# A change to a kernel

A Trainium2 kernel in raw Bass. Each change is traced through the code before it is run; then its result is given, and at the end why.

## The inputs

From the reference program:

~~~python
D_MODEL = 1024
BATCH = 1
SEQ = 512
DEPTH = 1
DEC_BATCH = 8
DEC_SEQ = 8
PAST_LEN = 4096
PAGE_SIZE = 128
M_HEADS = 4
M_DK = D_MODEL // 8
M_DV = D_MODEL // M_HEADS
G_HEADS = 4
G_DK = D_MODEL // 8
G_DV = D_MODEL // G_HEADS
G_RANK = 16
G_TAU = 16.0
D_FF = 2688
CONV_W = 3
PLE_DIM = 256
CHUNK = 64
EPS = 1e-6
MQK_W = M_HEADS * M_DK
MV_W = M_HEADS * M_DV
GK_W = G_HEADS * G_DK
GV_W = G_HEADS * G_DV
IN_SIZES = [MQK_W, MQK_W, MV_W, M_HEADS, M_HEADS, MV_W,
            GK_W, GK_W, GV_W, G_RANK, GV_W,
            D_MODEL, D_MODEL]
N_IN = sum(IN_SIZES)
SPLIT_IDX = [int(v) for v in np.cumsum(IN_SIZES)[:-1]]
kernel_name = "mlstm_gla_gated_hybrid_step"
_drawn_inputs = setup_inputs
def setup_inputs(seed: int = 0) -> dict:
    key = jax.random.key(seed)
    ks = iter(jax.random.split(key, 40))
    def nrm(shape, scale):
        return jax.random.normal(next(ks), shape, jnp.float32) * scale
    def gain(shape):
        return 1.0 + nrm(shape, 0.05)
    d = {}
    d['x_prompt'] = nrm((BATCH, SEQ, D_MODEL), 1.0)
    d['x_sample'] = nrm((DEC_BATCH, DEC_SEQ, D_MODEL), 1.0)
    d['state_mlstm_C'] = nrm((DEPTH, DEC_BATCH, M_HEADS, M_DK, M_DV), 0.05)
    d['state_mlstm_n'] = nrm((DEPTH, DEC_BATCH, M_HEADS, M_DK), 0.5)
    d['state_mlstm_m'] = nrm((DEPTH, DEC_BATCH, M_HEADS), 1.0)
    d['state_gla_S'] = nrm((DEPTH, DEC_BATCH, G_HEADS, G_DK, G_DV), 0.1)
    d['state_ffn_conv'] = nrm((DEPTH, DEC_BATCH, CONV_W - 1, D_FF), 1.0)
    d['p_prompt'] = nrm((DEPTH, BATCH, SEQ, PLE_DIM), 1.0)
    d['p_sample'] = nrm((DEPTH, DEC_BATCH, DEC_SEQ, PLE_DIM), 1.0)
    d['norm_mix_g'] = gain((DEPTH, D_MODEL))
    d['w_in'] = nrm((DEPTH, D_MODEL, N_IN), D_MODEL ** -0.5)
    d['b_mi'] = nrm((DEPTH, M_HEADS), 0.1)
    d['b_mf'] = jnp.linspace(3.0, 6.0, M_HEADS, dtype=jnp.float32)[None, :] + nrm((DEPTH, M_HEADS), 0.1)
    d['g_mnorm'] = gain((DEPTH, MV_W))
    d['w_lr2'] = nrm((DEPTH, G_RANK, GK_W), G_RANK ** -0.5)
    d['b_lr2'] = nrm((DEPTH, GK_W), 0.1)
    d['g_gnorm'] = gain((DEPTH, GV_W))
    d['w_pa'] = nrm((DEPTH, MV_W, D_MODEL), MV_W ** -0.5)
    d['w_pb'] = nrm((DEPTH, GV_W, D_MODEL), GV_W ** -0.5)
    d['w_o'] = nrm((DEPTH, D_MODEL, D_MODEL), 0.5 * D_MODEL ** -0.5)
    d['norm_ffn_g'] = gain((DEPTH, D_MODEL))
    d['w_up'] = nrm((DEPTH, D_MODEL, 2 * D_FF), D_MODEL ** -0.5)
    d['conv_w'] = nrm((DEPTH, CONV_W, D_FF), CONV_W ** -0.5)
    d['conv_b'] = nrm((DEPTH, D_FF), 0.02)
    d['w_down'] = nrm((DEPTH, D_FF, D_MODEL), 0.5 * D_FF ** -0.5)
    d['norm_ple_g'] = gain((DEPTH, D_MODEL))
    d['w_ple_gate'] = nrm((DEPTH, D_MODEL, D_MODEL), D_MODEL ** -0.5)
    d['w_ple_proj'] = nrm((DEPTH, PLE_DIM, D_MODEL), 0.5 * PLE_DIM ** -0.5)
    d['final_norm_g'] = gain((D_MODEL,))
    return d
def setup_inputs(seed=0):
    import zlib
    import numpy as np
    out = dict(_drawn_inputs(seed))
    spreads = {}
    factors = {'g_mnorm': 7.476, 'g_gnorm': 6.989, 'conv_b': 8.0, 'norm_ple_g': 133.857}
    for name, (base, spread) in spreads.items():
        noise = np.random.default_rng([zlib.crc32(name.encode()), seed]).standard_normal(out[name].shape)
        drawn = base * np.exp(spread * noise) if base else spread * noise
        out[name] = __import__('jax').numpy.asarray(drawn.astype(out[name].dtype))
    for name, factor in factors.items():
        out[name] = (out[name] * factor).astype(out[name].dtype)
    return out
~~~

## The kernel

This version passes the check below. Parts that the changes do not touch are left out, as marked.

~~~python
from contextlib import ExitStack
import numpy as np
import concourse.bass as bass
from concourse import mybir
F32 = mybir.dt.float32
F32R = mybir.dt.float32r
I8 = mybir.dt.int8
ALU = mybir.AluOpType
ACT = mybir.ActivationFunctionType
P = 128
D = 1024
KT = D // P
TP, NB, LS = 512, 8, 8
TS = NB * LS
T = TP + TS
HALF = T // 2
EARLY = 6
H = 4
DK, DV = 128, 256
L = 128
NC = TP // L
FF = 2688
FT = FF // P
PLE = 256
PK = PLE // P
RANK = 16
TAU = 16.0
EPS = 1e-6
NY_POOL = 3
NGT = 4
WARM_PRODUCTS = 15
IDLE_PRODUCTS = 7
V_BY_VECTOR = {"mv": (1, 3), "gv": (0, 1, 3)}
UW = 2048
NORM_MIX, NORM_M, NORM_G, NORM_FFN, NORM_PLE, NORM_OUT = range(6)
PROMPT_LEVELS = [64, 32, 16, 8, 4, 2, 1]
SAMPLE_LEVELS = [4, 2, 1]
ZMO, ZGG, ZGA, ZGB = 0, 8, 16, 24
def chunk_span(c):
    return (c * L, L) if c < NC else (TP, TS)
def plan():
# ... lines 42 to 48 left out
    sched = [("norm_in",)]
    def lo(u):
        if u >= 1 and u + 1 < len(units) and units[u + 1] != ("pgate", 4):
            sched.append(("lo", u + 1))
    def unit(kind, i, after=None, before=()):
        u = at[(kind, i)]
        sched.append(("unit", u))
        late = {"mv": 1, "gv": 1, "up": -1, "down": -1, "pproj": 4, "pgate": -1}.get(kind, 0)
        halves = kind == "pgate" and u + 1 < len(units) and units[u + 1] != ("pgate", 4)
        if late < 0 and kind != "pgate":
            lo(u)
        sched.extend(before)
        for n in range(2 if kind == "pgate" else len(tiles_of(kind, i))):
            sched.append(("tile", u, n))
            if halves and n == 0:
                sched.append(("lo_half", u + 1, 0))
            ahead = n == late and (kind, i) in (("gb", 3), ("pa", 3))
            if ahead:
                lo(u)
            sched.extend((after or {}).get(n, ()))
            if n == late and not ahead:
                lo(u)
    def units_of(kind, n, after):
        for i in range(n):
            unit(kind, i, {0: after.get(2 * i, ()), 1: after.get(2 * i + 1, ())})
# ... lines 74 to 86 left out
    def lpre(c, g):
        return [("lsub", c, g), ("lmul", c, g)]
    def gpre(c):
        return [("gpre", c), ("lsub", c, 0), ("gmul", c), ("lmul", c, 0)]
# ... lines 91 to 112 left out
    units_of("pb", 4, {})
    units_of("wo", 4, {})
    for i in range(FT):
        unit("up", i, before=(("rsum", 1), ("rspread", 1)) if i == 0 else ())
    for i in range(2 * KT):
        unit("down", i)
    unit("pproj", 0, {KT - 2: [("rsum", 2)]}, )
    out = {11: [("rsum", 3)], 13: [("rspread", 3), ("yout", 0)], 14: [("yout", 1), ("yout", 2)],
           15: [("yout", n) for n in range(3, 5)]}
    for i in range(4):
        unit("pgate", i, {n: out.get(2 * i + n, ()) for n in range(2)}, before=(("rspread", 2),) if i == 0 else ())
    for i in (2, 3):
        for n in (2, 3):
            g = 2 * i + n + 2
# ... lines 127 to 129 left out
            sched.append(("split", at[("pgate", 4)]))
    for i in (4, 5):
        unit("pgate", i, {n: out.get(2 * i + 4 + n, ()) for n in range(2)}, before=(("rroot", 3),) if i == 4 else ())
    sched += [("rsum", 4), ("rspread", 4)]
    return units, sched
MID = {("mq", 1, 0): {4: ("rspread", 0)},
       ("up", 0, 0): {KT - 1: ("rsum", 1)}, ("up", 0, 1): {4: ("rspread", 1)},
       ("pgate", 0, 0): {KT: ("rspread", 2)}}
SPANS = [(2 * L, T), (0, 2 * L)]
X_PIECES = [(0, 1), (1, 2), (2, 4), (4, 6), (6, 8)]
SECOND_HALF = {1: 1, 3: 2, 5: 3, 13: 5}
PLE_ORDER = [(0, n) for n in range(KT)] + [(1, (n + 4) % KT) for n in range(KT)]
def chunks_of(n):
    return {3: (2, 3, 4), 4: (0, 1)}.get(n, tuple(range(NC + 1)))
def levels_of(c, g):
    return (PROMPT_LEVELS if c < NC else SAMPLE_LEVELS)[2 * g:2 * g + 2]
# ... lines 146 to 156 left out
                                       4: (12, 13), 5: (14, 15)}[i]]
    return [(kind, 2 * i), (kind, 2 * i + 1)]
def aux_jobs(stage):
    if stage[0] in ("rsum", "gkt"):
        return 1 + (stage[0] == "gkt")
    if stage[0] in ("rspread", "bt", "la", "misc"):
        return 1 if stage == ("rspread", 3) else 2
    if stage[0] == "rows":
        return 3 if stage[1] == 3 else 0
    if stage[0] == "m1":
        return 4
    if stage[0] in ("m2", "gout"):
        return 2 * H
    if stage[0] == "lev":
        return len(levels_of(*stage[1:]))
    if stage[0] in ("hout", "hk"):
        return 1 if stage[0] == "hout" else 4
    return 0
def build(nc, ins, outs):
    units, sched = plan()
    tile_at, job_at, nt, nj = {}, {}, 0, 0
    bank_of, use_of, bank0 = [], [], 0
# ... lines 179 to 186 left out
        job_at[s] = nj
# ... lines 188 to 194 left out
    zs = nc.dram_tensor("gate_scratch", [32, P, T], F32).ap()
    hs = nc.dram_tensor("residual_scratch", [KT, P, T], F32).ap()
    with ExitStack() as ctx:
        base = 16512
        where = [base]
        def at(name, shape, dt, offset):
            return nc.alloc_sbuf_tensor_at(name, shape, dt, offset=offset)
        def put(name, shape, dt=F32):
            n = int(np.prod(shape[1:])) * (1 if dt == I8 else 4)
            t = at(name, shape, dt, where[0])
            where[0] += (n + 31) // 32 * 32
            return t
        ident = put("ident", [P, P])
        ones = put("ones", [P, P])
        cmask = put("cmask", [P, 8, P // 2], I8)
        NMASK = where[0]
# ... lines 211 to 223 left out
        CONVST = where[0]
        convst = put("convst", [P, FT, NB, 2])
        stat = put("stat", [P, 3, NC + 1])
        wraw = put("wraw", [P, 2, UW])
        whi = put("whi", [P, 2, UW], F32R)
        wlo = put("wlo", [P, 2, UW], F32R)
        X = where[0]
# ... lines 231 to 233 left out
        VM = X + 36864
        vm = at("vm", [P, NC + 1, H, DV + 1], F32, VM)
        xT = at("xT", fm, F32, VM)
        VG = VM + 20576
# ... lines 238 to 245 left out
        QM = VG + 20480
# ... lines 247 to 258 left out
        QG = QM + 18432
# ... lines 260 to 266 left out
        ST = QG + 18432
        st = [at(f"st{i}", [P, NB, DV + 1], F32, ST + 8224 * i) for i in range(2)]
        gst = at("gst", [P, 2, H, DV], F32, ST + 8224)
        acc0 = at("acc0", [P, T], F32, ST)
        sq = at("sq", [P, 2, T], F32, ST + 2304)
# ... lines 272 to 278 left out
        QB = G0 + 8192
# ... lines 280 to 285 left out
        MK = QB + 6400 + 1056
# ... lines 287 to 290 left out
        rs = at("rs", [P, T], F32, MK + 4608)
        SM = MK + 6912
# ... lines 293 to 295 left out
        rscol = at("rscol", [P, NC + 1], F32, SM + 448)
# ... lines 297 to 300 left out
        both = [(at("both0", [P, 4, P], F32R, VG + 18432), 0), (at("both1", [P, 2, P], F32R, SM + 992), 4),
                (at("both2", [P, 2, P], F32R, CONVST), 6)]
# ... lines 303 to 316 left out
        FS = X + 36864 + 2 * FT * T * 4
        GW = 2 + TP + NB * (2 + LS)
        gbuf = at("gbuf", [P, GW], F32, FS)
        cv = at("cv", [P, GW], F32, FS + 2400)
        sg = at("sg", [P, GW], F32, FS + 4800)
        vrs = at("vrs", [P, T], F32, FS + 7200)
        af = at("af", [P, T], F32, FS + 9504)
        acc = at("acc", [P, T], F32, FS + 11808)
        sq2 = at("sq2", [P, T], F32, FS + 14112)
        rsv = at("rsv", [P, T], F32, FS + 16416)
        convout = at("convout", [P, FT, 2 + 2 * NB], F32, FS + 18720)
        sqp = [sq2, af]
# ... lines 329 to 338 left out
        ps = ctx.enter_context(nc.psum_tensor("ps", [P, 2, 2, 512], F32))
        aux = ctx.enter_context(nc.psum_tensor("aux", [P, 4, 512], F32))
        def sem(name):
            return ctx.enter_context(nc.semaphore(name))
        def sems(name, n):
            return [sem(f"{name}{i}") for i in range(n)]
# ... lines 345 to 358 left out
        aux_ready = sem("aux_ready")
        aux_free = sems("aux_free", 4)
# ... lines 361 to 363 left out
        ident_in = sem("ident_in")
# ... lines 365 to 376 left out
        ms_ready = sem("ms_ready")
        ms_root = sem("ms_root")
        rs_diag = sem("rs_diag")
        rs_ready = sem("rs_ready")
# ... lines 381 to 456 left out
        h3_sq = sem("h3_sq")
# ... lines 458 to 460 left out
        y_ready = sem("y_ready")
        y_out = sem("y_out")
        block = ctx.enter_context(nc.Block())
        def two(ap):
            return ap.rearrange("p (a b) -> p a b", a=2)
        def tile(t):
            return ps[:, t % 2, :, 0:HALF]
        def bcast(ap, n, where_):
            shape = list(ap.shape)
            return ap.unsqueeze(where_).broadcast_to(shape[:where_] + [n] + shape[where_:])
        def f32(ap):
            return ap.bitcast(F32)
        def pair_no(which, p):
            return 2 * (which == "g") + p
        ST_LOADED = [16, 80, 96, 160]
        def hm_of(x, k):
            return x[k // 4][:, k % 4, :]
        def both_of(k):
            x, k0 = both[0 if k < 4 else 1 if k < 6 else 2]
            return x[:, k - k0, :]
        def half_of(e):
            return slice(TS * e, TS * (e + 1))
        h_out_of, tn_need, copied, norms = {}, {}, 0, 0
        for s in sched:
            if s[0] in ("m2", "gout"):
                copied += H
# ... lines 487 to 493 left out
        def m1_no(c):
            return (c + 1) % (NC + 1)
        def pair_of(which):
            return (qt_s, ktok_s, att_s, kh_s, v2_s) if which == "m" else (qt, ktok, att, kh, v2)
        def xl_buffer(c, g, n):
            return (xl01[:, 0], xl01[:, 1], xl2[:, 0], xl3[:, 0])[2 * (g % 2) + n]
        @block.sync
        def _(sp):
            sp.dma_start(gains[:, :, :], ins["gains"]).then_inc(gains_in, 16)
            for u, (kind, i) in enumerate(units):
# ... lines 504 to 507 left out
                if (kind, i) == ("mv", 2):
                    sp.wait_ge(aux_ready, job_at[("rows", 3)] + 3)
                    for h in range(H):
                        for k, x in enumerate((r1, ri)):
# ... lines 512 to 521 left out
                else:
# ... lines 523 to 538 left out
                    else:
                        sp.dma_start(wraw[:, s, :], ins[src][i % 4 if kind == "pgate" else i, :, :]).then_inc(raw_in[s], 16)
            for g, (a, n) in enumerate(PLE_ORDER[:KT + NY_POOL]):
                sp.wait_ge(yp_ready if a else y_ready, g - a * KT + 1)
                lo, hi = SPANS[a]
                sp.dma_start(outs["yT"][:, n, lo:hi], yt[:, n, lo:hi]).then_inc(y_out, 16)
        NCONST = 11 * 16
        def raw_count(u):
            return 16 * (u // 2 + 1)
        def width(u):
            kind, i = units[u]
            if kind == "down":
                return 11 * P if i % 2 == 0 else 10 * P
            return UW
        def used(eng, u):
            kind, i = units[u]
            if kind == "down" and i % 2 == 0:
                eng.wait_ge(half_done, i // 2 + 1)
            else:
                eng.wait_ge(tile_ready, tiles_until[u])
        @block.gpsimd
        def _(pool):
            pool.wait_ge(rs_ready, 5)
            lo, hi = SPANS[1]
            for k, (_, n) in enumerate(PLE_ORDER[KT:KT + NY_POOL]):
                pool.wait_ge(y_pre, k + 1)
                nc.gpsimd.tensor_tensor(yt[:, n, lo:hi], yt[:, n, lo:hi], rsv[:, lo:hi], ALU.mult)\
                    .then_inc(yp_ready, 1)
        @block.tensor
        def _(pe):
            def bank(j):
                if use_of[j] > 1:
                    pe.wait_ge(aux_free[bank_of[j]], use_of[j] - 1)
                return aux[:, bank_of[j], :]
            def slot(t):
                if t >= 2:
                    pe.wait_ge(tile_free[t % 2], t // 2)
            def rsum(n):
                if n == 4:
                    for _ in range(IDLE_PRODUCTS):
                        nc.tensor.matmul(ps[:, 0, 1, 0:P], ones[:, :], ones[:, :], start=True, stop=True)
                pe.wait_ge(sq_sum, n + 1)
                src, b = acc if n else acc0, bank(job_at[("rsum", n)])
                for c in chunks_of(n):
                    t0, ln = chunk_span(c)
                    mm = nc.tensor.matmul(b[0:ln, c:c + 1], src[:, t0:t0 + ln], ones[:, 0:1], start=True, stop=n < 4)
                    if n == 4:
                        if c == 0:
                            pe.wait_ge(h3_sq, 2 * KT)
                        mm = nc.tensor.matmul(b[0:ln, c:c + 1], sqp[(2 * KT - 1) % 2][:, t0:t0 + ln], ones[:, 0:1],
                                              start=False, stop=True)
                mm.then_inc(aux_ready, 1)
            def rspread(n):
                pe.wait_ge(rs_diag, n + 1)
                j, d = job_at[("rspread", n)], vrs if n else sq[:, 1]
                if n >= 3:
                    b, (lo, hi) = bank(j), SPANS[n - 3]
                    full = min(hi, TP)
                    mm = nc.tensor.matmul(b[:, 0:full - lo], ones[:, :], d[:, lo:full], start=True, stop=True)
                    if hi > TP:
                        mm = nc.tensor.matmul(b[:, TP - lo:hi - lo], ones[0:TS, :], d[0:TS, TP:], start=True, stop=True)
                    mm.then_inc(aux_ready, 1)
                    if n == 4:
                        nc.tensor.matmul(bank(j + 1)[:, 0:full - lo], ones[:, :], d[:, lo:full], start=True, stop=True)\
                            .then_inc(aux_ready, 1)
                    return
                nc.tensor.matmul(bank(j), ones[:, :], d[:, 0:TP], start=True, stop=True).then_inc(aux_ready, 1)
                nc.tensor.matmul(bank(j + 1)[:, 0:TS], ones[0:TS, :], d[0:TS, TP:], start=True, stop=True)\
                    .then_inc(aux_ready, 1)
            def rows_of(x):
                return lambda k: x[:, k, :]
            def mid_stage(s):
                (rsum if s[0] == "rsum" else rspread)(s[1])
            def product(t, blocks, hi, lo, s, start=True, stop=True, ready=None, mid={}, low_part=None):
                for n, (col, k) in enumerate(blocks):
                    if n in mid:
                        mid_stage(mid[n])
                    if ready:
                        for q, before in ready:
                            pe.wait_ge(q, before + k + 1)
                    first, last = start and n == 0, stop and n == len(blocks) - 1
                    wh, wl = whi[:, s, col:col + P], wlo[:, s, col:col + P]
# ... lines 621 to 638 left out
            def span_product(t, place, s, low_part, ready=None, mid={}):
                (lo, hi), m = SPANS[place[0]], place[1] % 2
                out = ps[:, t % 2, 0, 0:hi - lo]
                if low_part is None:
                    for k in range(KT):
                        for q, before in ready or ():
                            pe.wait_ge(q, before + k + 1)
                        col = (2 * k + m) * P
                        wh, wl = whi[:, s, col:col + P], wlo[:, s, col:col + P]
# ... lines 648 to 693 left out
            for s in sched:
# ... lines 695 to 790 left out
                            mm = nc.tensor.matmul(b[r, 0:HALF], misc_w[:, k, :], xT[:, k, a * HALF:(a + 1) * HALF],
                                                  start=k < 4, stop=k >= 4)
                        mm.then_inc(aux_ready, 1)
                elif s[0] == "rspread" and s[1] >= 3:
                    rspread(s[1])
                elif s[0] == "rows" and s[1] == 3:
                    pe.wait_ge(row_exp, 4)
                    pe.wait_ge(const_in, NCONST)
# ... lines 799 to 802 left out
                    b = bank(j + 1)
                    nc.tensor.transpose(b[0:TS, 0:P], rr[:, TP:T], ident[:, :]).then_inc(aux_ready, 1)
                    b = bank(j + 2)
                    n = NC + NB
# ... lines 807 to 947 left out
        def _(dve):
            V = nc.vector
            n_step = [0]
            def link(ins):
                n_step[0] += 1
                ins.then_inc(dve_step, 1)
                dve.wait_ge(dve_step, n_step[0])
            def job(j):
                dve.wait_ge(aux_ready, j + 1)
                return aux[:, bank_of[j], :]
            def free(ins, j):
                ins.then_inc(aux_free[bank_of[j]], 1)
            V.memset(ones[:, :], 1.0).then_inc(ones_set, 1)
            V.memset(reset[:, :], 1.0)
            V.memset(qb[:, :, :, :], 0.0)
            V.memset(stat[:, :, :], 1.0)
            V.memset(rscol[:, :], 1.0)
            link(V.memset(rowc[:, :, :], 0.0))
            V.memset(reset[:, 0:TP:L], 0.0)
            V.memset(reset[:, TP:T:LS], 0.0).then_inc(init_done, 1)
            dve.wait_ge(init_done, 1)
            lv = 0
            ng = {"gt": 0, "stg": 0, "tn": 0, "vs": 0}
            def lo_part(u):
                s, n = u % 2, width(u)
                dve.wait_ge(split_hi, u + 1)
                V.tensor_tensor(wlo[:, s, 0:n], wraw[:, s, 0:n], f32(whi[:, s, 0:n]), ALU.subtract)\
                    .then_inc(split_lo, 1)
            def lo_half(u, half):
                s, n = u % 2, width(u) // 2
                cols = slice(half * n, (half + 1) * n)
                dve.wait_ge(split_hi, u + 1)
                i = V.tensor_tensor(wlo[:, s, cols], wraw[:, s, cols], f32(whi[:, s, cols]), ALU.subtract)
                if half == 1:
                    i.then_inc(split_lo, 1)
            def rsum(n, j):
                ms, y, t = stat[:, 0, :], rscol[:, :] if n == 0 else stat[:, 1, :], stat[:, 2, :]
                b = job(j)
                c0, c1 = chunks_of(n)[0], min(chunks_of(n)[-1] + 1, NC)
                i = V.tensor_scalar(ms[:, c0:c1], b[:, c0:c1], 1.0 / D, EPS, ALU.mult, ALU.add)
                if NC in chunks_of(n):
                    for e in range(2):
                        i = V.tensor_scalar(ms[half_of(e), NC:], b[0:TS, NC:NC + 1], 1.0 / D, EPS, ALU.mult, ALU.add)
                free(i, j)
                dve.wait_ge(aux_free[bank_of[j]], use_of[j])
                dve.sem_inc(ms_ready, 1)
                if n != 3:
                    rroot(n)
            def rroot(n):
                ms, y, t = stat[:, 0, :], rscol[:, :] if n == 0 else stat[:, 1, :], stat[:, 2, :]
                c0, c1 = chunks_of(n)[0], min(chunks_of(n)[-1] + 1, NC)
                dve.wait_ge(ms_root, n + 1)
                link(V.reciprocal(y, y))
                link(V.scalar_tensor_tensor(t, y, -0.5, y, ALU.mult, ALU.mult))
                link(V.tensor_tensor(t, t, ms, ALU.mult))
                link(V.scalar_tensor_tensor(y, t, 1.5, y, ALU.add, ALU.mult))
                if n == 0:
                    dve.wait_ge(ident_in, 16)
                d = vrs if n else sq[:, 1]
                i = V.tensor_tensor(d[:, c0 * P:c1 * P].rearrange("p (c s) -> p c s", s=P),
                                    bcast(ident[:, :], c1 - c0, 1), bcast(y[:, c0:c1], P, 2), ALU.mult)
                if NC in chunks_of(n):
                    i = V.tensor_scalar(d[0:TS, TP:], ident[0:TS, 0:TS], y[0:TS, NC:NC + 1], None, ALU.mult)
                i.then_inc(rs_diag, 1)
            def rspread(n, j):
                out = rsv if n else rs
                if n >= 3:
                    lo, hi = SPANS[n - 3]
                    free(V.tensor_copy(out[:, lo:hi], job(j)[:, 0:hi - lo]), j)
                    dve.wait_ge(aux_free[bank_of[j]], use_of[j])
                    dve.sem_inc(rs_ready, 1)
                    return
                free(V.tensor_copy(out[:, 0:TP], job(j)), j)
                i = V.tensor_copy(out[:, TP:], job(j + 1)[:, 0:TS])
                free(i, j + 1)
                for a in range(2):
                    dve.wait_ge(aux_free[bank_of[j + a]], use_of[j + a])
                dve.sem_inc(rs_ready, 1)
            def split_lo_of(dst, src, hi, done):
                V.tensor_tensor(dst, src, f32(hi), ALU.subtract).then_inc(done, 1)
            def add_square(n, x):
                if n == 0:
                    link(V.tensor_tensor(acc[:, :], x, x, ALU.mult))
                else:
                    link(V.tensor_tensor(sq2[:, :], x, x, ALU.mult))
                    i = V.tensor_tensor(acc[:, :], acc[:, :], sq2[:, :], ALU.add)
                    if n == KT - 1:
                        i.then_inc(sq_sum, 1)
                    else:
                        link(i)
            def evac(kind, i, t):
# ... lines 1039 to 1047 left out
                elif kind in ("mo", "gg", "ga", "gb"):
                    k = ng["stg"]
                    ng["stg"] += 1
                    if k >= 2:
                        dve.wait_ge(stg_out[k % 2], 16 * (k // 2))
                    V.tensor_tensor(two(stg[:, k % 2, :]), full, two(rs[:, :]), ALU.mult).then_inc(fr, 1)
                elif kind == "pa":
                    g = gt_take()
                    V.tensor_tensor(two(merged[:, i, :]), full, two(gt[:, g % NGT, :]), ALU.mult).then_inc(fr, 1)
                    dve.wait_ge(fr, t // 2 + 1)
                    dve.sem_inc(gt_used, 1)
                elif kind == "pb":
# ... lines 1060 to 1062 left out
                    g = gt_take()
                    V.tensor_tensor(two(gt[:, g % NGT, :]), full, two(gt[:, g % NGT, :]), ALU.mult).then_inc(fr, 1)
                    dve.wait_ge(fr, t // 2 + 1)
                    link(V.tensor_tensor(merged[:, i, :], merged[:, i, :], gt[:, g % NGT, :], ALU.add))
# ... lines 1067 to 1153 left out
            def merge_ple(g):
                n, (lo, hi) = PLE_ORDER[g][1], SPANS[g // KT]
                x = sgp[:, g % 2, 0:hi - lo]
                if g == 0:
                    dve.wait_ge(pj_ready, KT // 2)
                dve.wait_ge(pg_sig, g + 1)
                link(V.tensor_tensor(x, x, pj[:, n, lo:hi], ALU.mult))
                V.tensor_tensor(h3[:, n, lo:hi], x, h2[:, n, lo:hi], ALU.add).then_inc(h3_new, 1)
# ... lines 1162 to 1174 left out
            def yout(n):
                lo, hi = SPANS[0]
                V.scalar_tensor_tensor(yt[:, n, lo:hi], h3[:, n, lo:hi], gains[:, NORM_OUT, n:n + 1],
                                       rsv[:, lo:hi], ALU.mult, ALU.mult).then_inc(y_ready, 1)
            def gt_take():
                k = ng["gt"]
                ng["gt"] += 1
                dve.wait_ge(gt_sig, k + 1)
                return k
            def tnorm(which, c):
# ... lines 1185 to 1188 left out
                S = [nsm[:, k, 0:hn] for k in range(6)]
# ... lines 1190 to 1207 left out
            def tnorm_apply(which, c):
# ... lines 1209 to 1211 left out
                S = [nsm[:, k, 0:hn] for k in range(6)]
# ... lines 1213 to 1227 left out
            for s in sched:
# ... lines 1229 to 1259 left out
                elif s[0] == "tile":
# ... lines 1261 to 1273 left out
                    elif i[1] in V_BY_VECTOR[kind]:
                        h, c = i
                        if kind == "gv" and h == 0:
                            dve.wait_ge(cp_out, 16)
                            dve.wait_ge(aux_ready, job_at[("m1", NC - 1)] + 4)
                        dve.wait_ge(tile_ready, t + 1)
                        dst = vm[:, c, h, 0:DV] if kind == "mv" else vg[:, c, h, :]
# ... lines 1281 to 1286 left out
                elif s[0] == "misc_scale":
# ... lines 1288 to 1295 left out
                    free(i, jm)
                    dve.wait_ge(aux_free[bank_of[jm]], use_of[jm])
                    dve.sem_inc(aux_free[bank_of[jm + 1]], 1)
                    V.tensor_tensor(misc_t[:, :], misc_t[:, :], rs[0:32, :], ALU.mult).then_inc(misc_out, 1)
                    for n in range(2):
                        dve.wait_ge(tile_free[n], 1)
                        V.tensor_tensor(mq[:, n, :], mq[:, n, :], rs[:, :], ALU.mult).then_inc(fm_ready, 1)
                elif s[0] == "both":
                    dve.wait_ge(a_lo, KT)
# ... lines 1305 to 1307 left out
                        i = V.tensor_copy(x[:, :, TS:], f32(alo[:, k0:k1, TP:T]))
                    i.then_inc(both_ready, 1)
                elif s[0] == "rspread":
                    if s[1] == 4:
                        for n in range(5, KT):
                            yout(n)
                        b, (lo, hi) = job(j), SPANS[1]
                        for _, n in PLE_ORDER[KT + NY_POOL:]:
                            V.scalar_tensor_tensor(yt[:, n, lo:hi], h3[:, n, lo:hi], gains[:, NORM_OUT, n:n + 1],
                                                   b[:, 0:hi - lo], ALU.mult, ALU.mult).then_inc(y_ready, 1)
                    else:
                        rspread(s[1], j)
                elif s[0] == "rroot":
                    rroot(s[1])
                elif s[0] == "yout":
                    yout(s[1])
                elif s[0] == "rows" and s[1] == 0:
                    dve.wait_ge(const_in, NCONST)
                    dve.wait_ge(misc_rows, 48)
                    R = [x[:, :] for x in rowt]
# ... lines 1328 to 1358 left out
                    def spread(dst, row, k):
                        for lo, hi, n, w, c0 in ((0, TP, NC, L, 0), (TP, T, NB, LS, NC)):
                            V.tensor_tensor(dst[:, lo:hi].rearrange("p (c s) -> p c s", s=w),
                                            row[:, lo:hi].rearrange("p (c s) -> p c s", s=w),
                                            bcast(rowc[:, k, c0:c0 + n], w, 2), ALU.add)
# ... lines 1364 to 1524 left out
                        def late(x):
                            return x.rearrange("p h (b s) -> p h b s", s=2 * w)[:, :, :, w:]
# ... lines 1527 to 1637 left out
        def _(act):
            A = nc.scalar
            n_step = [0]
            def link(ins):
                n_step[0] += 1
                ins.then_inc(act_step, 1)
                act.wait_ge(act_step, n_step[0])
            def hi_part(u):
                s, n = u % 2, width(u)
                act.wait_ge(raw_in[s], raw_count(u))
                if u >= 2:
                    used(act, u - 2)
                A.activation(whi[:, s, 0:n], wraw[:, s, 0:n], ACT.Copy).then_inc(split_hi, 1)
            def root(src, dst, done):
                A.activation(dst, src, ACT.Sqrt).then_inc(done, 1)
# ... lines 1653 to 1660 left out
            def gate_load():
                k = ng["gl"]
                if k >= len(gate_use):
                    return
                ng["gl"] += 1
                if k >= NGT:
                    act.wait_ge(gt_used, k - NGT + 1)
                z = gate_use[k][0]
                act.wait_ge(stg_out[z % 2], 16 * (z // 2 + 1))
                act.dma_start(gt[:, k % NGT, :], zs[z, :, :]).then_inc(gt_in[k % NGT], 16)
            def gate_sigmoid():
                k = ng["gt"]
                ng["gt"] += 1
                act.wait_ge(gt_in[k % NGT], 16 * (k // NGT + 1))
                silu = gate_use[k][1]
                if silu:
                    m = sum(x[1] for x in gate_use[:k])
                    if m:
                        act.wait_ge(silu_used, m)
                A.activation(sgt[:, :] if silu else gt[:, k % NGT, :], gt[:, k % NGT, :], ACT.Sigmoid).then_inc(gt_sig, 1)
            def square(g):
                n, (lo, hi) = PLE_ORDER[g][1], SPANS[g // KT]
                act.wait_ge(h3_new, g + 1)
                if g >= 2:
                    m = g - 2
                    if m % KT == KT - 1:
                        act.wait_ge(sq_sum, 4)
                    else:
                        act.wait_ge(sq_used, m - m // KT + 1)
                A.activation(sqp[g % 2][:, lo:hi], h3[:, n, lo:hi], ACT.Square).then_inc(h3_sq, 1)
                if 0 <= g - KT < NY_POOL:
                    A.activation(yt[:, n, lo:hi], h3[:, n, lo:hi], ACT.Copy,
                                 scale=gains[:, NORM_OUT, n:n + 1]).then_inc(y_pre, 1)
            def state_load(q):
                if q == 2:
                    for k in range(4):
                        act.wait_ge(st_out[0][k], 16 * 2)
                    act.wait_ge(cp_out, 32)
                src = ins["C_in"] if q < 2 else ins["S_in"]
                for e in range(2):
                    act.dma_start(st[e][:, :, 0:DV], src[2 * (q % 2) + e, :, :, :]).then_inc(st_in[e], 16)
            def state_reload(q, i):
                src = ins["C_in"] if q < 2 else ins["S_in"]
                for e in range(2):
                    act.wait_ge(st_out[e][i], 16 * q)
                    act.dma_start(st[e][:, i:NB:4, 0:DV], src[2 * (q % 2) + e, :, i:NB:4, :]).then_inc(st_in[e], 16)
            def copy_out(j, dst, src_p, wd):
                act.wait_ge(aux_ready, j + 1)
                i = A.activation(dst, aux[0:src_p, bank_of[j], 0:wd], ACT.Copy)
                i.then_inc(aux_free[bank_of[j]], 1)
                act.wait_ge(aux_free[bank_of[j]], use_of[j])
                act.sem_inc(h_out, 1)
# ... lines 1713 to 1718 left out
            for s in sched:
# ... lines 1720 to 1744 left out
                elif s[0] == "tile":
# ... lines 1746 to 1793 left out
                    elif kind == "wo":
# ... lines 1795 to 1798 left out
                        A.activation(ahi[:, i, :], hst[:, i % 2, :], ACT.Copy,
                                     scale=gains[:, NORM_FFN, i:i + 1]).then_inc(c_hi, 1)
                    elif kind == "gate":
                        act.wait_ge(ff_g, 2 * i + 1)
                        A.activation(convout[:, i, 0:2], gbuf[:, TP:TP + 2], ACT.Copy)
                        A.activation(convout[:, i, 2:].rearrange("p (b s) -> p b s", s=2),
                                     gbuf[:, 2 + TP:].rearrange("p (b s) -> p b s", s=2 + LS)[:, :, LS:],
                                     ACT.Copy).then_inc(ff_g, 1)
                        act.wait_ge(ff_cv, i + 1)
                        A.activation(sg[:, 2:], cv[:, 2:], ACT.Sigmoid).then_inc(ff_sg, 1)
                    elif kind == "val":
                        act.wait_ge(ff_pre, i + 1)
                        if i == 0:
                            act.wait_ge(hs_out[0], 16 * KT // 2)
                            act.wait_ge(hs_out[1], 16 * KT // 2)
                        A.activation(achi[:, i, :], af[:, :], ACT.Copy).then_inc(ff_hi, 1)
                        if i == FT - 1:
                            act.wait_ge(tile_ready, tt + 1)
# ... lines 1817 to 1820 left out
                    elif kind == "down" and i == 0:
                        act.wait_ge(p_in, 16)
                        A.activation(phi[:, :, :], praw[:, :, :], ACT.Copy).then_inc(p_hi, PK)
                    elif kind == "pproj":
                        if i == 0:
                            act.wait_ge(h2_new, KT)
                        if i < KT // 2:
                            for k in (2 * i, 2 * i + 1):
                                A.activation(ehi[:, k, :], h2[:, k, :], ACT.Copy,
                                             scale=gains[:, NORM_PLE, k:k + 1]).then_inc(e_hi, 1)
                        else:
                            act.wait_ge(tile_ready, tt + 1)
                            A.activation(pj[:, i, :].rearrange("p (a b) -> p a b", a=2), ps[:, tt % 2, :, 0:HALF],
                                         ACT.Copy).then_inc(tile_free[tt % 2], 1)
                            act.wait_ge(tile_free[tt % 2], tt // 2 + 1)
                            act.sem_inc(pj_ready, 1)
# ... lines 1837 to 1842 left out
                            square(k)
                elif s[0] == "rsum":
                    n = s[1]
                    act.wait_ge(ms_ready, n + 1)
                    root(stat[:, 0, :], rscol[:, :] if n == 0 else stat[:, 1, :], ms_root)
                elif s == ("rspread", 4):
                    lo, hi = SPANS[1]
                    act.wait_ge(aux_ready, j + 2)
                    A.activation(rsv[:, lo:hi], aux[:, bank_of[j + 1], 0:hi - lo], ACT.Copy).then_inc(rs_ready, 1)
                    for k, (_, n) in enumerate(PLE_ORDER[KT + NY_POOL:]):
                        act.wait_ge(y_ready, KT + k + 1)
                        act.dma_start(outs["yT"][:, n, lo:hi], yt[:, n, lo:hi]).then_inc(y_out, 16)
                elif s[0] == "both":
# ... lines 1856 to 1858 left out
                elif s == ("rows", 0):
                    act.wait_ge(row_abs, 1)
                    x = rowt[ROW_T][:, :]
                    link(A.activation(x, x, ACT.Exp, scale=-1.0))
                    A.activation(x, x, ACT.Ln, bias=1.0).then_inc(row_ln, 1)
                elif s == ("rows", 2):
                    act.wait_ge(row_pre, 1)
# ... lines 1866 to 1967 left out
def pack(w, width):
    k, n = w.shape
    v = w.reshape(k // P, P, n // width, width).transpose(2, 1, 0, 3)
    return np.ascontiguousarray(v).reshape(n // width, P, k // P * width)
def vec(g):
    return np.ascontiguousarray(g.reshape(-1, P).T)
# ... lines 1974 to 1988 left out
def kernel(x_prompt, x_sample, state_mlstm_C, state_mlstm_n, state_mlstm_m, state_gla_S,
# ... lines 1990 to 1995 left out
    def tokens(p, s):
        x = np.concatenate([a(p).reshape(TP, -1), a(s).reshape(TS, -1)], axis=0)
        return np.ascontiguousarray(x.T.reshape(-1, P, T).transpose(1, 0, 2))
# ... lines 1999 to 2007 left out
    up = a(w_up)[0].reshape(D, 2, FT, P).transpose(0, 2, 1, 3).reshape(D, 2 * FF)
# ... lines 2009 to 2028 left out
    ins = {n: nc.dram_tensor(f"in_{n}", x.shape, mybir.dt.from_np(x.dtype), kind="ExternalInput").ap()
# ... lines 2030 to 2032 left out
    outs = {n: nc.dram_tensor(f"out_{n}", s, F32, kind="ExternalOutput").ap() for n, s in shapes.items()}
# ... lines 2034 to 2038 left out
    cv = conv.transpose(2, 1, 0).reshape(2 + 2 * NB, FF)
# ... lines 2040 to 2047 left out
~~~

## The check

Each version is built for the chip and then run in the instruction-level simulator with its race detector on. The run must end, and the outputs must be finite and agree with the reference within bounds. A version can fail by a data race, a semaphore race, a deadlock, NaN or inf, wrong values, a read of memory that it has not written, or a refusal by the build. The simulator fills memory that was never written with NaN and refuses most reads of bytes that still belong to an earlier tile.

## Change 1, to the kernel above

~~~diff
--- before.py
+++ after.py
@@ -113,14 +113,14 @@
     units_of("pb", 4, {})
     units_of("wo", 4, {})
     for i in range(FT):
-        unit("up", i, before=(("rsum", 1), ("rspread", 1)) if i == 0 else ())
+        unit("up", i, before=(("rsum", 1),) if i == 0 else ())
     for i in range(2 * KT):
         unit("down", i)
     unit("pproj", 0, {KT - 2: [("rsum", 2)]}, )
-    out = {11: [("rsum", 3)], 13: [("rspread", 3), ("yout", 0)], 14: [("yout", 1), ("yout", 2)],
+    out = {11: [("rsum", 3)], 13: [("yout", 0)], 14: [("yout", 1), ("yout", 2)],
            15: [("yout", n) for n in range(3, 5)]}
     for i in range(4):
-        unit("pgate", i, {n: out.get(2 * i + n, ()) for n in range(2)}, before=(("rspread", 2),) if i == 0 else ())
+        unit("pgate", i, {n: out.get(2 * i + n, ()) for n in range(2)})
     for i in (2, 3):
         for n in (2, 3):
             g = 2 * i + n + 2
@@ -130,11 +130,10 @@
             sched.append(("split", at[("pgate", 4)]))
     for i in (4, 5):
         unit("pgate", i, {n: out.get(2 * i + 4 + n, ()) for n in range(2)}, before=(("rroot", 3),) if i == 4 else ())
-    sched += [("rsum", 4), ("rspread", 4)]
+    sched += [("rsum", 4), ("rroot", 4)]
     return units, sched
 MID = {("mq", 1, 0): {4: ("rspread", 0)},
-       ("up", 0, 0): {KT - 1: ("rsum", 1)}, ("up", 0, 1): {4: ("rspread", 1)},
-       ("pgate", 0, 0): {KT: ("rspread", 2)}}
+       ("up", 0, 0): {KT - 1: ("rsum", 1)}}
 SPANS = [(2 * L, T), (0, 2 * L)]
 X_PIECES = [(0, 1), (1, 2), (2, 4), (4, 6), (6, 8)]
 SECOND_HALF = {1: 1, 3: 2, 5: 3, 13: 5}
@@ -157,10 +156,12 @@
                                        4: (12, 13), 5: (14, 15)}[i]]
     return [(kind, 2 * i), (kind, 2 * i + 1)]
 def aux_jobs(stage):
-    if stage[0] in ("rsum", "gkt"):
-        return 1 + (stage[0] == "gkt")
+    if stage[0] == "rsum":
+        return 2 if stage[1] in (1, 2) else 1
+    if stage[0] == "gkt":
+        return 2
     if stage[0] in ("rspread", "bt", "la", "misc"):
-        return 1 if stage == ("rspread", 3) else 2
+        return 2
     if stage[0] == "rows":
         return 3 if stage[1] == 3 else 0
     if stage[0] == "m1":
@@ -224,6 +225,7 @@
         CONVST = where[0]
         convst = put("convst", [P, FT, NB, 2])
         stat = put("stat", [P, 3, NC + 1])
+        epsc = put("epsc", [P, 1])
         wraw = put("wraw", [P, 2, UW])
         whi = put("whi", [P, 2, UW], F32R)
         wlo = put("wlo", [P, 2, UW], F32R)
@@ -480,6 +482,14 @@
             return x[:, k - k0, :]
         def half_of(e):
             return slice(TS * e, TS * (e + 1))
+        def sums_of(n, j):
+            k, (lo, hi) = bank_of[j], SPANS[n - 3] if n >= 3 else (0, T)
+            if n >= 3:
+                return aux[:, k, 0:hi - lo], lo, hi
+            assert bank_of[j + 1] == k + 1
+            return aux[:, k:k + 2, 0:HALF], lo, hi
+        def like(n, ap):
+            return ap if n >= 3 else two(ap)
         h_out_of, tn_need, copied, norms = {}, {}, 0, 0
         for s in sched:
             if s[0] in ("m2", "gout"):
@@ -578,30 +588,29 @@
                     for _ in range(IDLE_PRODUCTS):
                         nc.tensor.matmul(ps[:, 0, 1, 0:P], ones[:, :], ones[:, :], start=True, stop=True)
                 pe.wait_ge(sq_sum, n + 1)
-                src, b = acc if n else acc0, bank(job_at[("rsum", n)])
+                j = job_at[("rsum", n)]
+                if n in (1, 2):
+                    for a in range(2):
+                        nc.tensor.matmul(bank(j + a)[:, 0:HALF], ones[:, :], acc[:, a * HALF:(a + 1) * HALF],
+                                         start=True, stop=True).then_inc(aux_ready, 1)
+                    return
+                if n >= 3:
+                    lo, hi = SPANS[n - 3]
+                    b = bank(j)[:, 0:hi - lo]
+                    mm = nc.tensor.matmul(b, ones[:, :], acc[:, lo:hi], start=True, stop=n == 3)
+                    if n == 4:
+                        pe.wait_ge(h3_sq, 2 * KT)
+                        mm = nc.tensor.matmul(b, ones[:, :], sqp[(2 * KT - 1) % 2][:, lo:hi], start=False, stop=True)
+                    mm.then_inc(aux_ready, 1)
+                    return
+                b = bank(j)
                 for c in chunks_of(n):
                     t0, ln = chunk_span(c)
-                    mm = nc.tensor.matmul(b[0:ln, c:c + 1], src[:, t0:t0 + ln], ones[:, 0:1], start=True, stop=n < 4)
-                    if n == 4:
-                        if c == 0:
-                            pe.wait_ge(h3_sq, 2 * KT)
-                        mm = nc.tensor.matmul(b[0:ln, c:c + 1], sqp[(2 * KT - 1) % 2][:, t0:t0 + ln], ones[:, 0:1],
-                                              start=False, stop=True)
+                    mm = nc.tensor.matmul(b[0:ln, c:c + 1], acc0[:, t0:t0 + ln], ones[:, 0:1], start=True, stop=True)
                 mm.then_inc(aux_ready, 1)
             def rspread(n):
                 pe.wait_ge(rs_diag, n + 1)
-                j, d = job_at[("rspread", n)], vrs if n else sq[:, 1]
-                if n >= 3:
-                    b, (lo, hi) = bank(j), SPANS[n - 3]
-                    full = min(hi, TP)
-                    mm = nc.tensor.matmul(b[:, 0:full - lo], ones[:, :], d[:, lo:full], start=True, stop=True)
-                    if hi > TP:
-                        mm = nc.tensor.matmul(b[:, TP - lo:hi - lo], ones[0:TS, :], d[0:TS, TP:], start=True, stop=True)
-                    mm.then_inc(aux_ready, 1)
-                    if n == 4:
-                        nc.tensor.matmul(bank(j + 1)[:, 0:full - lo], ones[:, :], d[:, lo:full], start=True, stop=True)\
-                            .then_inc(aux_ready, 1)
-                    return
+                j, d = job_at[("rspread", n)], sq[:, 1]
                 nc.tensor.matmul(bank(j), ones[:, :], d[:, 0:TP], start=True, stop=True).then_inc(aux_ready, 1)
                 nc.tensor.matmul(bank(j + 1)[:, 0:TS], ones[0:TS, :], d[0:TS, TP:], start=True, stop=True)\
                     .then_inc(aux_ready, 1)
@@ -791,8 +800,6 @@
                             mm = nc.tensor.matmul(b[r, 0:HALF], misc_w[:, k, :], xT[:, k, a * HALF:(a + 1) * HALF],
                                                   start=k < 4, stop=k >= 4)
                         mm.then_inc(aux_ready, 1)
-                elif s[0] == "rspread" and s[1] >= 3:
-                    rspread(s[1])
                 elif s[0] == "rows" and s[1] == 3:
                     pe.wait_ge(row_exp, 4)
                     pe.wait_ge(const_in, NCONST)
@@ -962,6 +969,7 @@
             V.memset(qb[:, :, :, :], 0.0)
             V.memset(stat[:, :, :], 1.0)
             V.memset(rscol[:, :], 1.0)
+            V.memset(epsc[:, :], EPS)
             link(V.memset(rowc[:, :, :], 0.0))
             V.memset(reset[:, 0:TP:L], 0.0)
             V.memset(reset[:, TP:T:LS], 0.0).then_inc(init_done, 1)
@@ -981,44 +989,46 @@
                 if half == 1:
                     i.then_inc(split_lo, 1)
             def rsum(n, j):
-                ms, y, t = stat[:, 0, :], rscol[:, :] if n == 0 else stat[:, 1, :], stat[:, 2, :]
-                b = job(j)
-                c0, c1 = chunks_of(n)[0], min(chunks_of(n)[-1] + 1, NC)
-                i = V.tensor_scalar(ms[:, c0:c1], b[:, c0:c1], 1.0 / D, EPS, ALU.mult, ALU.add)
-                if NC in chunks_of(n):
-                    for e in range(2):
-                        i = V.tensor_scalar(ms[half_of(e), NC:], b[0:TS, NC:NC + 1], 1.0 / D, EPS, ALU.mult, ALU.add)
+                if n:
+                    if n < 3:
+                        rroot(n)
+                    return
+                ms, b = stat[:, 0, :], job(j)
+                i = V.tensor_scalar(ms[:, 0:NC], b[:, 0:NC], 1.0 / D, EPS, ALU.mult, ALU.add)
+                for e in range(2):
+                    i = V.tensor_scalar(ms[half_of(e), NC:], b[0:TS, NC:NC + 1], 1.0 / D, EPS, ALU.mult, ALU.add)
                 free(i, j)
                 dve.wait_ge(aux_free[bank_of[j]], use_of[j])
                 dve.sem_inc(ms_ready, 1)
-                if n != 3:
-                    rroot(n)
+                rroot(n)
             def rroot(n):
-                ms, y, t = stat[:, 0, :], rscol[:, :] if n == 0 else stat[:, 1, :], stat[:, 2, :]
-                c0, c1 = chunks_of(n)[0], min(chunks_of(n)[-1] + 1, NC)
                 dve.wait_ge(ms_root, n + 1)
+                if n:
+                    j = job_at[("rsum", n)]
+                    x, lo, hi = sums_of(n, j)
+                    y, t = rsv[:, lo:hi], cv[:, lo:hi]
+                    link(V.reciprocal(y, y))
+                    link(V.scalar_tensor_tensor(t, y, -0.5 / D, y, ALU.mult, ALU.mult))
+                    free(V.scalar_tensor_tensor(like(n, t), x, EPS * D, like(n, t), ALU.add, ALU.mult), j)
+                    dve.wait_ge(aux_free[bank_of[j]], use_of[j])
+                    if n < 3:
+                        dve.sem_inc(aux_free[bank_of[j + 1]], 1)
+                    link(V.scalar_tensor_tensor(y, t, 1.5, y, ALU.add, ALU.mult))
+                    dve.sem_inc(rs_ready, 1)
+                    return
+                y, t = rscol[:, :], stat[:, 2, :]
                 link(V.reciprocal(y, y))
                 link(V.scalar_tensor_tensor(t, y, -0.5, y, ALU.mult, ALU.mult))
-                link(V.tensor_tensor(t, t, ms, ALU.mult))
+                link(V.tensor_tensor(t, t, stat[:, 0, :], ALU.mult))
                 link(V.scalar_tensor_tensor(y, t, 1.5, y, ALU.add, ALU.mult))
-                if n == 0:
-                    dve.wait_ge(ident_in, 16)
-                d = vrs if n else sq[:, 1]
-                i = V.tensor_tensor(d[:, c0 * P:c1 * P].rearrange("p (c s) -> p c s", s=P),
-                                    bcast(ident[:, :], c1 - c0, 1), bcast(y[:, c0:c1], P, 2), ALU.mult)
-                if NC in chunks_of(n):
-                    i = V.tensor_scalar(d[0:TS, TP:], ident[0:TS, 0:TS], y[0:TS, NC:NC + 1], None, ALU.mult)
-                i.then_inc(rs_diag, 1)
+                dve.wait_ge(ident_in, 16)
+                V.tensor_tensor(sq[:, 1, 0:TP].rearrange("p (c s) -> p c s", s=P), bcast(ident[:, :], NC, 1),
+                                bcast(y[:, 0:NC], P, 2), ALU.mult)
+                V.tensor_scalar(sq[0:TS, 1, TP:], ident[0:TS, 0:TS], y[0:TS, NC:NC + 1], None, ALU.mult)\
+                    .then_inc(rs_diag, 1)
             def rspread(n, j):
-                out = rsv if n else rs
-                if n >= 3:
-                    lo, hi = SPANS[n - 3]
-                    free(V.tensor_copy(out[:, lo:hi], job(j)[:, 0:hi - lo]), j)
-                    dve.wait_ge(aux_free[bank_of[j]], use_of[j])
-                    dve.sem_inc(rs_ready, 1)
-                    return
-                free(V.tensor_copy(out[:, 0:TP], job(j)), j)
-                i = V.tensor_copy(out[:, TP:], job(j + 1)[:, 0:TS])
+                free(V.tensor_copy(rs[:, 0:TP], job(j)), j)
+                i = V.tensor_copy(rs[:, TP:], job(j + 1)[:, 0:TS])
                 free(i, j + 1)
                 for a in range(2):
                     dve.wait_ge(aux_free[bank_of[j + a]], use_of[j + a])
@@ -1308,17 +1318,17 @@
                         i = V.tensor_copy(x[:, :, TS:], f32(alo[:, k0:k1, TP:T]))
                     i.then_inc(both_ready, 1)
                 elif s[0] == "rspread":
+                    rspread(s[1], j)
+                elif s[0] == "rroot":
                     if s[1] == 4:
                         for n in range(5, KT):
                             yout(n)
-                        b, (lo, hi) = job(j), SPANS[1]
+                    rroot(s[1])
+                    if s[1] == 4:
+                        lo, hi = SPANS[1]
                         for _, n in PLE_ORDER[KT + NY_POOL:]:
                             V.scalar_tensor_tensor(yt[:, n, lo:hi], h3[:, n, lo:hi], gains[:, NORM_OUT, n:n + 1],
-                                                   b[:, 0:hi - lo], ALU.mult, ALU.mult).then_inc(y_ready, 1)
-                    else:
-                        rspread(s[1], j)
-                elif s[0] == "rroot":
-                    rroot(s[1])
+                                                   rsv[:, lo:hi], ALU.mult, ALU.mult).then_inc(y_ready, 1)
                 elif s[0] == "yout":
                     yout(s[1])
                 elif s[0] == "rows" and s[1] == 0:
@@ -1843,12 +1853,16 @@
                             square(k)
                 elif s[0] == "rsum":
                     n = s[1]
-                    act.wait_ge(ms_ready, n + 1)
-                    root(stat[:, 0, :], rscol[:, :] if n == 0 else stat[:, 1, :], ms_root)
-                elif s == ("rspread", 4):
+                    if n:
+                        act.wait_ge(aux_ready, j + aux_jobs(s))
+                        x, lo, hi = sums_of(n, j)
+                        A.activation(like(n, rsv[:, lo:hi]), x, ACT.Sqrt, bias=epsc[:, :], scale=1.0 / D)\
+                            .then_inc(ms_root, 1)
+                    else:
+                        act.wait_ge(ms_ready, 1)
+                        root(stat[:, 0, :], rscol[:, :], ms_root)
+                elif s == ("rroot", 4):
                     lo, hi = SPANS[1]
-                    act.wait_ge(aux_ready, j + 2)
-                    A.activation(rsv[:, lo:hi], aux[:, bank_of[j + 1], 0:hi - lo], ACT.Copy).then_inc(rs_ready, 1)
                     for k, (_, n) in enumerate(PLE_ORDER[KT + NY_POOL:]):
                         act.wait_ge(y_ready, KT + k + 1)
                         act.dma_start(outs["yT"][:, n, lo:hi], yt[:, n, lo:hi]).then_inc(y_out, 16)
~~~

### Trace

1. The diff, hunk by hunk.
- `plan`: drops `("rspread", 1..4)` and adds `("rroot", 4)` at the end.
- `MID`: drops the rspread 1 and 2 entries.
- `aux_jobs`: rsum 1 and 2 take two jobs; rsum 0, 3 and 4 take one; rspread always takes two.
- `epsc`: a new 4-byte column, padded to 32 bytes.
- `sums_of`, `like`: new views of one or two `aux` banks, with an assert on adjacent banks.
- PE: rsum n≥1 multiplies by all of `ones`, giving sums replicated over 128 partitions; rspread is only for n=0.
- DVE: `epsc` memset; `rsum`, `rroot` and `rspread` rewritten; `rsv` and `cv` used in place of `stat` and `vrs`.
- DVE tail: the last `yt` products read `rsv`.
- ACT: a Sqrt straight from `aux` into `rsv`; the copy of the old rspread 4 is gone.

2. Job counts. PE issues rsum 1 as jobs j and j+1, each with `.then_inc(aux_ready, 1)`. ACT waits for `j + aux_jobs(s)` = j+2, the value reached after both. For n=3 and 4 there is one increment and a wait for j+1. `("rroot", 4)` falls to `return 0`, and `rroot` fetches `job_at[("rsum", n)]`, so it needs no job. ACT's `j` is assigned in omitted lines, but the removed branch already used it for its own stage. The counts agree.

3. Bank adjacency. `assert bank_of[j + 1] == k + 1` fails if j lands on bank 3. The lines that fill `bank_of` are left out, so neither success nor failure can be derived. This stays a residual build risk.

4. PE shapes. HALF = 576/2 = 288 fp32 columns, 1152 bytes, inside a 2 KiB bank. n=3 has 576-256 = 320 columns and n=4 has 256. Output is [128, cols] with `ones[:, :]` as stationary operand, so every partition receives the sum over features. For n=4, the first product has `start=True, stop=False`, then PE waits `h3_sq` for 16 and adds the last square with `start=False`. Only that group uses the bank in between. The Trainium skill's PSUM page says a start flag clears the bits of the whole bank; each bank here carries a single group, so nothing is lost.

5. Arithmetic. ACT gives y = sqrt(x/D + EPS), with EPS per partition from `epsc`. DVE takes y = 1/y, then t = -0.5/D·y², then t = (x + EPS·D)·t = -0.5(x/D + EPS)y², then y = (t + 1.5)·y. This is the former Newton step. For n=1, `like` makes t [128,2,288], matching `aux[:, k:k+2, 0:288]`, and half a holds tokens 288a onward as PE wrote them. The values are right.

6. Operand legality. The third DVE instruction takes one PSUM input (x) and one SBUF input (t), which the PSUM page allows. ACT reads PSUM and writes fp32 SBUF. `epsc` is a [128,1] fp32 bias. It is memset before the linked `rowc` memset, and ACT's first read comes after DVE raises `sq_sum`, PE multiplies and `aux_ready` rises. It is written and ordered.

7. DVE's own dependencies. Does the fourth instruction read t too early? The third is not linked, but it increments `aux_free[bank_of[j]]` and DVE waits for `use_of[j]`. PE could write use u only after u-1 frees, so the value u comes from this instruction. The read of t is closed by that wait. Bank j+1 is then released with `sem_inc`, after both banks were read, and ACT had finished because `ms_root` was awaited. No two engines touch the bank together.

8. Semaphore sequences. `ms_root` gets one ACT increment per n, and DVE waits for n+1: 1 to 5. `ms_ready` is raised once and awaited once. `rs_diag` reaches 1 and PE awaits 1. `rs_ready`: rspread 0 gives 1, and rroot 1, 2, 3, 4 give 2 to 5. Pool waits for 5, after the linked last write of `rsv[:, 0:256]`. Pool and DVE then read it with no later writer.

9. Can the order deadlock? For rsum 1, PE reaches it inside the first up tile at `KT - 1`, needing `sq_sum` 2 from DVE before its rsum stage. ACT waits for PE, then DVE for ACT. None of the three awaits that tile's evacuation. At the tail, rsum 3 follows g=11 and `rroot` 3 stands before g=12; ACT's Sqrt lies between. At the end PE needs `sq_sum` 5 and 16 squares, ACT roots, and DVE performs `rroot` 4. Its preceding youts 5 to 7 need only rsv[256:576], set at `rroot` 3. yout(0) at g=13 also follows it. No cycle appears.

10. ACT now writes `rsv` earlier. Could it overwrite the gate norm still being read? For rsum 3 it writes columns 256 to 575, which belong to g = 0..7. PE first waits for `sq_sum` 4, reached only after the squares of all eight, hence after merge, sigmoid and evacuation. Columns 0 to 255, for g = 8..15, stay intact until rsum 4, behind `h3_sq` 16. For rsum 2 the up tiles are far behind. Closed by `sq_sum` and `h3_sq`.

11. `rsv` also overlaps the older `rs`. VG = VM+20576, QM = VG+20480, QG = QM+18432 and ST = QG+18432 put ST at X+114784; `rsv` is at X+36864+96768+16416 = X+150048. G0 is defined in an omitted line, so the exact overlap cannot be formed. DVE's reads in gate evacuations precede its `sq_sum` 2 increment, which PE awaits before ACT can write. Those printed readers are ordered.

12. `cv` as scratch is the other moved tenancy. At n=1 it is written after rsum 1, before the first up evacuation; columns 0 to 575 fit in GW = 594. ACT's sigmoid reads come later, behind `ff_cv`. At n=2 to 4 the up stage's use is over. Does a PLE buffer, for example `phi`, `sgp` or `yt`, lie over FS+2400? Those allocations are omitted (329 to 338 among them). `phi` is still read by the last pproj tile after rsum 2, so an overlay would hurt, but no printed line shows one.

13. `acc` is read by PE at rsum 3 in columns 256 to 575 while DVE may already add span 1 into columns 0 to 255: disjoint bytes. For n=2, the next accumulation follows DVE's `rroot(2)`, hence the matmuls. Space grows by 32 bytes, a small step whose total cannot be formed. All offsets that derive from X shift together.

14. Weighing. Every printed semaphore, shape and formula closes. The riskiest new access is ACT's direct write of `rsv` over earlier data, closed by `sq_sum` through PE into `aux_ready`. What remains open is unseen: bank adjacency under the assert and the neighbours of `cv`. The forecast is a pass.

Verdict before the run: it passes the check (chance of passing: 77 in 100).

### Result

The version passed the check.

## Why change 1 passed

A near version failed with a data race:

~~~text
PsumBankConflict: PSUM bank conflict (core 0): Activation READ(aux) and the earlier DVE READ(aux) both use PSUM bank 4, partitions 0-31, and nothing orders them: the earlier instruction is DVE instruction #875 and engine Activation is only synchronized with DVE instructions through #872.
Prior Instruction I-12255 : DVE TensorScalarPtr wait:S[aux_ready]>=243 out=[dt.float32@vrs_159_set:[[576, 128], [1, 576]]] in=[dt.float32@aux_set:[[2048, 128], [512, 2], [1, 288]], 0.0009765625, 0.000001] op0=AluOpType.mult reverse0=False op1=AluOpType.add reverse1=False apply_transpose=False is_tensor_scalar_addr=False is_scalar_tensor_tensor=False is_tensor_tensor_scan=False negate_second_output=False 
[cut]
~~~

From that version to this one:

~~~diff
--- before.py
+++ after.py
@@ -991,7 +991,4 @@
             def rsum(n, j):
                 if n:
-                    dve.wait_ge(aux_ready, j + aux_jobs(("rsum", n)))
-                    x, lo, hi = sums_of(n, j)
-                    V.tensor_scalar(like(n, vrs[:, lo:hi]), x, 1.0 / D, EPS, ALU.mult, ALU.add)
                     if n < 3:
                         rroot(n)
@@ -1005,24 +1002,24 @@
                 dve.sem_inc(ms_ready, 1)
                 rroot(n)
-            def newton(y, t, ms):
-                link(V.scalar_tensor_tensor(t, y, -0.5, y, ALU.mult, ALU.mult))
-                link(V.tensor_tensor(t, t, ms, ALU.mult))
-                link(V.scalar_tensor_tensor(y, t, 1.5, y, ALU.add, ALU.mult))
             def rroot(n):
                 dve.wait_ge(ms_root, n + 1)
                 if n:
                     j = job_at[("rsum", n)]
-                    lo, hi = sums_of(n, j)[1:]
-                    y = rsv[:, lo:hi]
-                    free(V.reciprocal(y, y), j)
+                    x, lo, hi = sums_of(n, j)
+                    y, t = rsv[:, lo:hi], cv[:, lo:hi]
+                    link(V.reciprocal(y, y))
+                    link(V.scalar_tensor_tensor(t, y, -0.5 / D, y, ALU.mult, ALU.mult))
+                    free(V.scalar_tensor_tensor(like(n, t), x, EPS * D, like(n, t), ALU.add, ALU.mult), j)
                     dve.wait_ge(aux_free[bank_of[j]], use_of[j])
                     if n < 3:
                         dve.sem_inc(aux_free[bank_of[j + 1]], 1)
-                    newton(y, cv[:, lo:hi], vrs[:, lo:hi])
+                    link(V.scalar_tensor_tensor(y, t, 1.5, y, ALU.add, ALU.mult))
                     dve.sem_inc(rs_ready, 1)
                     return
-                y = rscol[:, :]
+                y, t = rscol[:, :], stat[:, 2, :]
                 link(V.reciprocal(y, y))
-                newton(y, stat[:, 2, :], stat[:, 0, :])
+                link(V.scalar_tensor_tensor(t, y, -0.5, y, ALU.mult, ALU.mult))
+                link(V.tensor_tensor(t, t, stat[:, 0, :], ALU.mult))
+                link(V.scalar_tensor_tensor(y, t, 1.5, y, ALU.add, ALU.mult))
                 dve.wait_ge(ident_in, 16)
                 V.tensor_tensor(sq[:, 1, 0:TP].rearrange("p (c s) -> p c s", s=P), bcast(ident[:, :], NC, 1),
~~~

The place most easily broken is the `aux` bank holding the sums, which now has two readers: ACT's `A.activation(like(n, rsv[:, lo:hi]), x, ACT.Sqrt, ...)` and DVE's `free(V.scalar_tensor_tensor(like(n, t), x, EPS * D, ...), j)`. A wait for PE alone would order neither against the other. The line that orders them is `dve.wait_ge(ms_root, n + 1)`: ACT increments `ms_root` when its read completes, and DVE touches x only afterwards.

The near version read the same sums in DVE's `rsum` before `rroot`, after only `dve.wait_ge(aux_ready, ...)`. ACT's Sqrt waited on `aux_ready` too. The message names this pair: a DVE TensorScalarPtr with `wait:S[aux_ready]>=243`, writing `vrs` from `aux`, and an Activation read of the same bank 4, partitions 0-31. The differing lines delete that early read and move DVE's only PSUM read behind the `ms_root` wait.

The rule comes from the message and from the skill's PSUM page: two engines on one bank and quadrant at once collide, reads against reads included. On trn2 overlapping reads raise PSUM_COLLISION and mostly return wrong data, so the near version risks harm on a chip (not run).

The trace in hindsight. The forecast was right. Step 7 decided it: ACT is finished because `ms_root` is awaited, so the two readers never share the bank.

In step 10 ACT's Sqrt itself waits only for `aux_ready`; the order it names runs through PE, which waits for `h3_sq` 2 * KT = 16 before its rsum 4 increment (columns 0 to 255) and for `sq_sum` 4 before its rsum 3 increment (columns 256 to 575).

Steps 3, 11 and 12 rested on left-out lines. The result settles the adjacency assert in step 3 and, for the simulator, the `cv` and `rsv` overlays.

To carry over. When a change makes a second engine read PSUM sums directly, check that one reader waits for the other's completion; both waiting for the matmul leaves a read against read bank conflict.
